# A change to a kernel

A Trainium2 kernel in Tile. Each change is traced through the code before it is run; then its result is given, and at the end why.

## The inputs

From the reference program:

~~~python
D_MODEL = 1024
BATCH = 1
SEQ = 512
DEPTH = 1
CTX_LEN = 256
GRID_W = 64
EPS = 1e-6
MIX_WIDTH = D_MODEL
GLA_WIDTH = MIX_WIDTH // 2
DIFF_WIDTH = MIX_WIDTH - GLA_WIDTH
GLA_HEADS = 4
GLA_DV = GLA_WIDTH // GLA_HEADS
GLA_DK = GLA_DV // 2
GLA_QK = GLA_HEADS * GLA_DK
GLA_GATE_RANK = 16
GLA_GATE_NORM = 16.0
GLA_CHUNK = 64
DIFF_HEADS = 4
DIFF_DV = DIFF_WIDTH // DIFF_HEADS
DIFF_DH = DIFF_DV // 2
ROPE_BASE = 10000.0
ROPE_AXIS_DIM = DIFF_DH // 2
Q_BLOCK = 128
FFN_HIDDEN = ((8 * D_MODEL // 3 + 255) // 256) * 256
IN_SIZES = (GLA_QK, GLA_QK, GLA_WIDTH, GLA_WIDTH, 2 * GLA_GATE_RANK, DIFF_WIDTH, DIFF_WIDTH, DIFF_WIDTH)
W_IN_COLS = sum(IN_SIZES)
CHUNK = 64
D_FF = 2816
A_HEADS = 8
A_HEAD_DIM = 64
A_Q_W = A_HEADS * A_HEAD_DIM
IDX_HEADS = 8
IDX_DIM = 64
TOPK_MAX = 256
B_HEADS = 8
QK_NOPE = 64
QK_ROPE = 32
V_DIM = 64
Q_LORA = 384
KV_LORA = 256
B_V_W = B_HEADS * V_DIM
ROPE_THETA = 10000.0
NUM_BUCKETS = 32
MAX_DISTANCE = 128
IN_COLS = sum(IN_SIZES_2)
def setup_inputs(seed=0):
    out = dict(first_inputs(seed))
    for name, value in second_inputs(seed + 1).items():
        if name != "x":
            out[name + "_2"] = value
    return out
def setup_inputs(seed=0):
    import zlib
    import numpy as np
    out = dict(_drawn_inputs(seed))
    spreads = {}
    factors = {'b_mod': 3.929,
     'norm1_g': 8.0,
     'gla_gate_bias': 8.0,
     'gla_norm_g': 8.0,
     'diff_q_norm_g': 8.0,
     'diff_k_norm_g': 8.0,
     'diff_lambda_q': 8.0,
     'diff_lambda_k': 8.0,
     'diff_norm_g': 36.022,
     'norm2_g': 8.0,
     'b_ada_2': 4.072,
     'g_ffn1_2': 8.0,
     'g_mix_2': 7.828,
     'g_cq_2': 8.0,
     'w_uq_2': 3.414,
     'g_ckv_2': 8.0,
     'w_uk_2': 3.861,
     'rel_bias_2': 20.722,
     'g_ffn2_2': 7.447}
    for name, (base, spread) in spreads.items():
        noise = np.random.default_rng([zlib.crc32(name.encode()), seed]).standard_normal(out[name].shape)
        drawn = base * np.exp(spread * noise) if base else spread * noise
        out[name] = __import__('jax').numpy.asarray(drawn.astype(out[name].dtype))
    for name, factor in factors.items():
        out[name] = (out[name] * factor).astype(out[name].dtype)
    return out
~~~

## The kernel

This version passes the check below. Parts that the changes do not touch are left out, as marked.

~~~python
from contextlib import ExitStack
from itertools import islice
import numpy as np
import concourse.bass as bass
import concourse.tile as tile
from concourse import mybir
from concourse._compat import with_exitstack
F32 = mybir.dt.float32
F32R = mybir.dt.float32r
BF16 = mybir.dt.bfloat16
I32 = mybir.dt.int32
U8 = mybir.dt.uint8
AF = mybir.ActivationFunctionType
ALU = mybir.AluOpType
AX = mybir.AxisListType
NT = 512
NCX = 256
KD = 8
EPS = 1e-6
BIG = 1.0e30
TAKEN = -3.0e38
LEVELS = (64, 32, 16, 8, 4, 2, 1)
GROUPS = ((0, 5), (5, 5), (10, 5), (15, 7))
NHID = 22
NA, NE, ND = 14, 4, 20
PG, PB, PC = 2, 4, 2
def _bucket_steps():
    n_at = list(range(0, 8)) + [8, 12, 16, 23, 32, 46, 64, 91]
    order, steps = [15], [-float(1 << 30)]
    for b in range(14, -1, -1):
        order.append(b)
        steps.append(-(n_at[b + 1] - 1.0))
    for b in range(1, 16):
        order.append(16 + b)
        steps.append(float(n_at[b]))
    return order, steps
def _constants():
    p = np.arange(128)
    cols = {}
    cols["ident"] = np.eye(128)
    perm = np.zeros((128, 128))
    perm[p, p ^ 16] = 1.0
    cols["perm"] = perm
    cols["dmask"] = (np.arange(32)[None, :] == (p % 32)[:, None]) * 1.0
    t = np.arange(NT)
    row, col = (t // 64).astype(np.float32), (t % 64).astype(np.float32)
    inv = (np.float32(10000.0) ** (-np.arange(16, dtype=np.float32) / np.float32(16))).astype(np.float32)
    f = np.arange(64)
    ang = (np.where((f // 32)[None, :] == 0, row[:, None], col[:, None]) * inv[f % 16][None, :]).astype(np.float32)
    sgn = np.where((f // 16) % 2 == 1, 1.0, -1.0)[None, :]
    tok = lambda a: a.reshape(4, 128, 64).transpose(1, 0, 2).reshape(128, 256)
    cols["cos"] = tok(np.cos(ang.astype(np.float64)))
    cols["sin"] = tok(np.sin(ang.astype(np.float64)) * sgn)
# ... lines 54 to 72 left out
    cols["chunkkey"] = ck
    return {k: np.ascontiguousarray(v, np.float32) for k, v in cols.items()}
_CONST_A = ("ident", "perm", "dmask", "freq", "steps", "q4mask")
def _feat(v):
    v = np.asarray(v)
    v = v.reshape(v.shape[:-1] + (v.shape[-1] // 128, 128))
    return np.moveaxis(v, -1, 0)
def _rows(w, kt):
    w = np.asarray(w)
    m = w.shape[1] // 128
    return np.ascontiguousarray(w.reshape(kt, 128, m, 128).transpose(2, 1, 0, 3)).reshape(m, 128, kt * 128)
def _modw(w):
    w = np.asarray(w)
    n = w.shape[1] // 1024
    return np.ascontiguousarray(w.reshape(8, 128, n, 8, 4, 32).transpose(2, 0, 1, 4, 3, 5)).reshape(n, 8, 128, 1024)
_SMALLS = (
    ("norm1_g", 8), ("norm2_g", 8), ("g_ffn1", 8), ("g_mix", 8), ("g_ffn2", 8), ("g_final", 8),
    ("b_mod", 48), ("b_ada", 72), ("gate_bias", 4), ("gla_norm", 1),
    ("diff_norm", 1), ("rb", 8), ("rb_prev", 8),
)
def pack(inp):
    g = {k: np.asarray(v) for k, v in inp.items()}
    out = {}
    out["xT"] = np.ascontiguousarray(g["x"][0].reshape(NT, 8, 128).transpose(2, 1, 0))
    out["ctxT"] = np.ascontiguousarray(g["ctx"][0].reshape(NCX, 8, 128).transpose(2, 1, 0))
    sm = {}
    out["c3"] = np.stack([_feat(g["c"][0]), _feat(g["c_ctx"]), _feat(g["c_2"][0])], axis=1).reshape(128, 24)
    for a, b in (("norm1_g", "norm1_g"), ("norm2_g", "norm2_g"), ("g_ffn1", "g_ffn1_2"), ("g_mix", "g_mix_2"),
                 ("g_ffn2", "g_ffn2_2"), ("b_mod", "b_mod"), ("b_ada", "b_ada_2")):
        sm[a] = _feat(g[b][0])
    out["g_lat"] = np.ascontiguousarray(np.broadcast_to(np.concatenate([g["g_cq_2"][0], g["g_ckv_2"][0]])[None], (128, 640)))
    sm["g_final"] = _feat(g["g_final_2"])
    sm["gate_bias"] = _feat(g["gla_gate_bias"][0].reshape(-1))
    sm["gla_norm"] = _feat(g["gla_norm_g"][0])
    swap = np.arange(64) ^ 16
    gq_, gk_ = g["diff_q_norm_g"][0], g["diff_k_norm_g"][0]
    lq, lk = (g[n][0].reshape(128) for n in ("diff_lambda_q", "diff_lambda_k"))
    out["diff_rows"] = np.ascontiguousarray(np.broadcast_to(np.concatenate([gq_, gq_[swap], gk_, gk_[swap], lq, lk])[None], (128, 512)))
    sm["diff_norm"] = _feat(g["diff_norm_g"][0])
    order, _ = _bucket_steps()
    rb = np.zeros((32, 8), np.float32)
    rp = np.zeros((32, 8), np.float32)
    for t in range(31):
        rb[t] = g["rel_bias_2"][order[t]]
        if t:
            rp[t] = g["rel_bias_2"][order[t - 1]]
    sm["rb"] = np.tile(rb, (4, 1))
    sm["rb_prev"] = np.tile(rp, (4, 1))
    out["smalls"] = np.ascontiguousarray(np.concatenate([sm[n].reshape(128, w) for n, w in _SMALLS], axis=1))
    cst = _constants()
    out["const_a"] = np.ascontiguousarray(np.concatenate([cst[n] for n in _CONST_A], axis=1))
    out["const_rope"] = np.ascontiguousarray(np.concatenate([cst["cos"], cst["sin"]], axis=1))
    out["const_gla"] = np.ascontiguousarray(np.concatenate([cst["levels"]], axis=1))
    out["const_seg"] = cst["seg"]
    out["const_chunk"] = np.ascontiguousarray(np.concatenate([cst["chunkrow"], cst["chunkkey"]], axis=1))
    out["pos"] = g["positions_2"].reshape(1, NT)
    out["w_mod"] = _modw(g["w_mod"][0][:, 2048:])
    w = g["w_mod"][0][:, :2048].reshape(8, 128, 2, 2, 512)
    out["w_mod0"] = np.ascontiguousarray(w.transpose(3, 0, 1, 2, 4)).reshape(2, 8, 128, 1024)
    out["w_ada"] = _modw(g["w_ada_2"][0])
    w = g["w_in"][0]
    gq, gk, gv, gr, gd, dq, dk, dv = np.split(w, np.cumsum([256, 256, 512, 512, 32, 512, 512])[:7], axis=1)
    out["w_fm"] = _rows(np.concatenate([gk, gq, gr], axis=1), 8)
    out["w_gd"] = np.ascontiguousarray(np.tile(gd.reshape(8, 128, 32).transpose(1, 0, 2), (1, 1, 4))).reshape(128, 1024)
    def tokw(v, per):
        kt, n = v.shape[0] // 128, v.shape[1]
        return np.ascontiguousarray(v.reshape(kt // per, per, 128, n).transpose(0, 2, 1, 3)).reshape(kt // per, 128, per * n)
    for nm, v in (("gv", gv), ("dq", dq), ("dk", dk), ("dv", dv)):
        out["w_" + nm] = tokw(v, 2)
    gu = np.zeros((2, 16, 2, 2, 128), np.float32)
    up = g["gla_gate_up"][0].reshape(2, 16, 2, 128)
    for z in range(2):
        gu[z, :, z] = up[z]
    out["gate_up"] = np.ascontiguousarray(gu.reshape(32, 4, 128).transpose(1, 0, 2)).reshape(128, 128)
    out["w_out"] = _rows(g["w_out"][0], 8)
    def ffn(a, b, name):
        t = _rows(a, 8)
        out[name + "_in"] = np.ascontiguousarray(t.reshape(2, NHID, 128, 1024).transpose(1, 2, 0, 3)).reshape(NHID, 128, 2048)
        for i, (k0, n) in enumerate(GROUPS):
            out[f"{name}_out{i}"] = _rows(b[k0 * 128:(k0 + n) * 128], n)
    ffn(g["w_ffn_in"][0], g["w_ffn_out"][0], "f0")
    ffn(g["w_ffn1_in_2"][0], g["w_ffn1_down_2"][0], "f1")
    ffn(g["w_ffn2_in_2"][0], g["w_ffn2_down_2"][0], "f2")
# ... lines 156 to 160 left out
    out["w_ckv"] = tokw(ckv, 4)
    uq = g["w_uq_2"][0].reshape(384, 8, 96)
    out["w_uq"] = _rows(np.concatenate([uq[:, :, 64:].reshape(384, 256), uq[:, :, :64].reshape(384, 512)], axis=1), 3)
    out["w_uk"] = _rows(g["w_uk_2"][0], 2)
    out["w_uv"] = tokw(g["w_uv_2"][0], 2)
# ... lines 166 to 170 left out
def kernel_body(ctx: ExitStack, tc: tile.TileContext, A: dict, out: bass.AP, dbg=None):
    nc = tc.nc
    V, SC, PE, GP = nc.vector, nc.scalar, nc.tensor, nc.gpsimd
    const = ctx.enter_context(tc.tile_pool(name="const", bufs=1))
    sp = ctx.enter_context(tc.tile_pool(name="s", bufs=1))
    sq_p = ctx.enter_context(tc.tile_pool(name="sq", bufs=5))
    wr = ctx.enter_context(tc.tile_pool(name="wr", bufs=3))
    wh = ctx.enter_context(tc.tile_pool(name="wh", bufs=8))
    wl = ctx.enter_context(tc.tile_pool(name="wl", bufs=8))
    dram = ctx.enter_context(tc.tile_pool(name="dram", bufs=1, space=bass.MemoryType.DRAM))
    tiny = ctx.enter_context(tc.tile_pool(name="tiny", bufs=10))
    ps_p = ctx.enter_context(tc.tile_pool(name="ps", bufs=1, space=bass.MemoryType.PSUM))
    def S(name, dt=F32):
        return sp.tile([128, 1024], dt, tag="a", name=name, bufs=NA)
    def E(name, dt=F32):
        return sp.tile([128, 1024], dt, tag="e", name=name, bufs=NE)
    def D(name, dt=F32):
        return sp.tile([128, 1024], dt, tag="d", name=name, bufs=ND)
    def SQ(name):
        return sq_p.tile([128, 256], F32, tag="sq", name=name)
    def T(name, n=4, dt=F32):
        t = tiny.tile([128, 16], dt, tag="t", name=name)
        return t[:, :n]
    def M(name, n=8):
        t = tiny.tile([128, 16], F32, tag="m", name=name, bufs=8)
        return t[:, :n]
    def G(name="g"):
        return ps_p.tile([128, 512], F32, tag="g", name=name, bufs=PG)
    def B(name="a"):
        return ps_p.tile([128, 512], F32, tag="b", name=name, bufs=PB)
    def C(name="c"):
        return ps_p.tile([128, 512], F32, tag="c", name=name, bufs=PC)
    def see(name, ap):
        if dbg is not None and name in dbg:
            nc.sync.dma_start(out=dbg[name], in_=ap)
    c3 = const.tile([128, 24], F32, name="c3")
    nc.sync.dma_start(out=c3, in_=A["c3"])
    widths = {"ident": 128, "perm": 128, "dmask": 32, "freq": 16, "steps": 1, "q4mask": 32}
    ca = const.tile([128, sum(widths.values())], F32, name="ca")
    nc.sync.dma_start(out=ca, in_=A["const_a"])
    cs, o = {}, 0
    for n in _CONST_A:
        cs[n] = ca[:, o:o + widths[n]]
        o += widths[n]
    ident = cs["ident"]
    smalls = const.tile([128, sum(w for _, w in _SMALLS)], F32, name="smalls")
    sm, o = {}, 0
    for n, w in _SMALLS:
        sm[n] = smalls[:, o:o + w]
        o += w
    xs = []
    def x_tiles(src, queue):
        xs[:] = [D(f"x{i}") for i in range(4)]
        for i in range(4):
            queue.dma_start(out=xs[i], in_=src[:, 2 * i:2 * i + 2, :])
    def xk(k):
        return xs[k // 2][:, (k % 2) * 512:(k % 2) * 512 + 512]
    nc.sync.dma_start(out=smalls, in_=A["smalls"])
    x_tiles(A["xT"], nc.sync)
    cT = [S(f"cT{i}") for i in range(2)]
    for i in range(2):
        nc.sync.dma_start(out=cT[i], in_=A["ctxT"][:, 4 * i:4 * i + 4, :])
    wm = {}
    def load_mod0(hq):
        for k in range(KD):
            wm[hq, k] = S("wm")
            nc.sync.dma_start(out=wm[hq, k], in_=A["w_mod0"][hq, k])
    load_mod0(0)
    ones = const.tile([128, 128], F32, name="ones")
    V.memset(ones, 1.0)
    csil = const.tile([128, 24], F32, name="csil")
    SC.activation(csil, c3, AF.Silu)
    modx = const.tile([128, 48], F32, name="modx")
    modc = const.tile([128, 16], F32, name="modc")
    mod2 = const.tile([128, 72], F32, name="mod2")
    def mod_raw(src):
        raw = wr.tile([128, 1024], F32, tag="raw", name="raw")
        nc.sync.dma_start(out=raw, in_=src)
        return raw
    def mod_close(ps, dst, bias):
        t = SQ("modt")
        q8 = lambda a: a.rearrange("p (q r) -> p q r", r=32)
        V.tensor_tensor(q8(t), q8(ps), cs["dmask"].unsqueeze(1).to_broadcast([128, 8, 32]), op=ALU.mult)
        r = T("modr", 8)
        V.tensor_reduce(r, q8(t), axis=AX.X, op=ALU.add)
        V.tensor_tensor(dst, r, bias, op=ALU.add)
    def mod_mm(p, lhsT, src, first, last):
        for g in range(4):
            PE.matmul(p[32 * g:32 * g + 32, :256], lhsT=lhsT, rhs=src[:, 256 * g:256 * g + 256],
                      start=first, stop=last, tile_position=(0, 32 * g))
    def mod_vec(src, ci, dst, bias, pool=False, late=0):
        acc = D("macc")
        for k in range(KD):
            raw = mod_raw(src[k])
            c = csil[:, ci * 8 + k:ci * 8 + k + 1]
            if pool:
                SC.activation(raw if k else acc, raw, AF.Copy, scale=c)
# ... lines 268 to 280 left out
        def __init__(self, tiles, width):
            self.tiles, self.width = tiles, width
        def __getitem__(self, key):
            i = key[1].start // self.width
            o = i * self.width
            return self.tiles[i][:, key[1].start - o:key[1].stop - o]
    def split_w(raw, n, eng=None):
        hi = wh.tile([128, 512], F32R, tag="hi", name="hi")
        lo = wl.tile([128, 512], F32R, tag="lo", name="lo")
        SC.copy(hi[:, :n], raw)
        (eng or V).tensor_tensor(lo[:, :n], raw, hi[:, :n].bitcast(F32), op=ALU.subtract)
        return hi, lo
    def load_raw(src, n):
        raw = wr.tile([128, 1024], F32, tag="raw", name="raw")
        nc.sync.dma_start(out=raw[:, :n], in_=src)
        return raw
    def load_w(src, n, eng=None, width=512, raw=None):
        raw = load_raw(src, n) if raw is None else raw
        ts = [split_w(raw[:, o:min(o + width, n)], min(width, n - o), eng) for o in range(0, n, width)]
        return tuple(Pieces(t, width) for t in zip(*ts))
    def mm3(ps, whi, wlo, xh, xl, first, last):
        PE.matmul(ps, lhsT=whi, rhs=xh, start=first, stop=False)
        PE.matmul(ps, lhsT=whi, rhs=xl, start=False, stop=False)
        PE.matmul(ps, lhsT=wlo, rhs=xh, start=False, stop=last)
    def mul(w, kt, ps, f, ks=None):
        hi, lo = w
        for k in ks or range(kt):
            c = slice(k * 128, k * 128 + 128)
            xh, xl = f(k)
            mm3(ps, hi[:, c], lo[:, c], xh, xl, k == 0, k == kt - 1)
    def half(f, hf):
        return lambda k: tuple(a[:, hf * 256:hf * 256 + 256] for a in f(k))
    def proj(src, kt, jobs, eng=None):
        w = load_w(src, kt * 128, eng)
        for ps, f in jobs:
            mul(w, kt, ps, f)
    def proj_halves(srcs, kt, outs, f):
        ws = [load_w(s, kt * 128) for s in srcs]
        for hf in range(2):
            for k in range(kt):
                c = slice(k * 128, k * 128 + 128)
                xh, xl = f(hf)(k)
                for (hi, lo), ps in zip(ws, outs):
                    mm3(ps[:, hf * 256:hf * 256 + 256], hi[:, c], lo[:, c], xh, xl, k == 0, k == kt - 1)
    lates = []
    def proj_tok(src, kt, per, n, toks, raw=None):
        us = [load_w(src[u], per * n, GP if u == 3 else None, 512, None if u else raw) for u in range(kt // per)]
        for f, evac in toks:
            ps = G("ptok")
            for k in range(kt):
                xh, xl = f(k)
                hi, lo = us[k // per]
                c = slice((k % per) * n, (k % per) * n + n)
                PE.matmul(ps[:, :n], lhsT=xh, rhs=hi[:, c], start=k == 0, stop=False)
                PE.matmul(ps[:, :n], lhsT=xh, rhs=lo[:, c], start=False, stop=False)
# ... lines 336 to 342 left out
    def emit(*gens):
        for g in gens:
            for _ in g:
                pass
    def chain(*gens):
        for g in gens:
            yield from g
    def step(g, n):
        for _ in islice(g, n):
            pass
    def pipeline(units, fill=None, n=0):
        live, units = [], iter(units)
# ... lines 355 to 366 left out
    def split(dst_hi, dst_lo, src):
        SC.copy(dst_hi, src)
        V.tensor_tensor(dst_lo, src, dst_hi.bitcast(F32), op=ALU.subtract)
    def rsq_cols(s, n, inv):
        h, y, t = T("rsh", n), T("rsy", n), T("rst", n)
        V.tensor_scalar(h, s, 0.5 * inv, 0.5 * EPS, op0=ALU.mult, op1=ALU.add)
        V.tensor_scalar(y.bitcast(I32), h.bitcast(I32), -0.5, 1593268703.0 - 2147483648.0, op0=ALU.mult, op1=ALU.add)
        for _ in range(3):
            for i in range(n):
                c = slice(i, i + 1)
                V.scalar_tensor_tensor(t[:, c], y[:, c], h[:, c], y[:, c], op0=ALU.mult, op1=ALU.mult)
            V.scalar_tensor_tensor(y, t, 1.5, y, op0=ALU.subtract, op1=ALU.mult)
        return y
    def rsq(v, n):
        y, t = T("rsy", n), T("rst", n)
        V.tensor_scalar(y.bitcast(I32), v.bitcast(I32), -0.5, 1597463007.0, op0=ALU.mult, op1=ALU.add)
        for _ in range(3):
            V.scalar_tensor_tensor(t, y, -0.5, y, op0=ALU.mult, op1=ALU.mult)
            V.tensor_tensor(t, t, v, op=ALU.mult)
            V.scalar_tensor_tensor(y, t, 1.5, y, op0=ALU.add, op1=ALU.mult)
        return y
    def add_square(acc, hf, k):
        t = SQ("nsq") if k else acc
        SC.activation(t, xh_(hf)(k), AF.Square)
        if k:
            V.tensor_tensor(acc, acc, t, op=ALU.add)
    def norm_factor(acc):
        ps = C("nps")
        for t in range(2):
            PE.matmul(ps[:, t:t + 1], lhsT=acc[:, t * 128:t * 128 + 128], rhs=ones[:, 0:1], start=True, stop=True)
        y = rsq_cols(ps[:, 0:2], 2, 1.0 / 1024)
        dg = SQ("ndg")
        V.tensor_tensor(dg.rearrange("p (t i) -> p t i", t=2), ident.unsqueeze(1).to_broadcast([128, 2, 128]),
                        y.unsqueeze(2).to_broadcast([128, 2, 128]), op=ALU.mult)
        pr = C("nbc")
        PE.matmul(pr[:, :256], lhsT=ones, rhs=dg, start=True, stop=True)
        return pr[:, :256]
    def modulated(ks, src, r, gs, sh, dst):
        for k in ks:
            hi, lo, *t = dst(k)
            t = t[0] if t else SQ("mt")
            V.scalar_tensor_tensor(t, src(k), gs[:, k:k + 1], r, op0=ALU.mult, op1=ALU.mult)
            SC.activation(hi, t, AF.Identity, bias=sh[:, k:k + 1])
            V.scalar_tensor_tensor(lo, t, sh[:, k:k + 1], hi.bitcast(F32), op0=ALU.add, op1=ALU.subtract)
    def gains(g, scale, name):
        t = const.tile([128, 8], F32, name=name)
        V.scalar_tensor_tensor(t, scale, 1.0, g, op0=ALU.add, op1=ALU.mult)
        return t
    def pair(t):
        return t[:, 0:512], t[:, 512:1024]
    def xh_(hf):
        return lambda k: xk(k)[:, hf * 256:hf * 256 + 256]
    def norm_x(g, scale, sh, name):
        h, gs = [], []
        def go(hf, acc):
            if not h:
                gs.append(gains(g, scale, name))
                h.extend(D(f"h{k}", F32R) for k in range(KD))
            r = norm_factor(acc)
            modulated(range(KD), xh_(hf), r, gs[0], sh, half(lambda k: pair(h[k]), hf))
        return (lambda k: pair(h[k])), go
    def add_out(ps, m, gate, hf=None):
        x = xk(m) if hf is None else xh_(hf)(m)
        V.scalar_tensor_tensor(x, ps, gate[:, m:m + 1], x, op0=ALU.mult, op1=ALU.add)
    def out_gemm(srcs, kt, f2, gate, after, halves=False, fill=0, last=None):
        if not halves:
            ms = range(4 if after is not None else KD)
            two = [(load_w(srcs[m], kt * 128), G("dn")) for m in range(2)]
            for ks in (range(kt - 1), range(kt - 1, kt)):
                for w, ps in two:
                    mul(w, kt, ps, f2(None), ks)
            for m in ms:
                if m < 2:
# ... lines 440 to 471 left out
    def by_half(f):
        return lambda hf: f if hf is None else half(f, hf)
    background = []
    def bg():
        while background:
            try:
                next(background[0])
                return
            except StopIteration:
                background.pop(0)
    def norm_f(g, scale, sh, name):
        N, tt, misc_ = {}, {}, []
        def go(hf, acc):
            if not misc_:
                misc_.append(gains(g, scale, name))
                dsh = const.tile([128, 4], F32, name=name + "d")
                V.tensor_tensor(dsh, sh[:, 4:8], sh[:, 0:4], op=ALU.subtract)
                misc_.append(dsh)
            for kh in range(2):
                tt[kh, hf] = S(f"tt{kh}{hf}")
                N[kh, hf] = [D(f"hq{kh}{hf}", F32R) for _ in range(2)]
            r = norm_factor(acc)
            def dst(k):
                c = slice((k % 4) * 256, (k % 4) * 256 + 256)
                hi, lo = N[k // 4, hf]
                return hi[:, c], lo[:, c], tt[k // 4, hf][:, c]
            modulated(range(KD), xh_(hf), r, misc_[0], sh, dst)
        def combine():
            dsh = misc_[1]
            c = lambda j: slice(j * 256, j * 256 + 256)
            t11, t12, t21, t22 = tt[0, 0], tt[0, 1], tt[1, 0], tt[1, 1]
            def done(key, t, eng):
                hi, lo = N[key] = [S("hs", F32R) for _ in range(2)]
                SC.copy(hi, t)
                eng.tensor_tensor(lo, t, hi.bitcast(F32), op=ALU.subtract)
# ... lines 507 to 517 left out
        def f(hf):
            def at_(k):
                c = slice((k % 4) * 256, (k % 4) * 256 + 256)
                return tuple(a[:, c] for a in N[k // 4, hf])
            return at_
        return (N, f, combine), go
    def ffn(name, h, gate, after, fill=1, before=None):
        N, f, combine = h
        src = lambda i, x: A[name + "_in"][i][:, x * 1024:x * 1024 + 1024]
        def prep(i):
            a, b, n = S("wga"), S("wup"), S("wsum")
            nc.sync.dma_start(out=b, in_=src(i, 1))
            nc.sync.dma_start(out=a, in_=src(i, 0))
            q0, q1 = slice(0, 512), slice(512, 1024)
            GP.tensor_tensor(n[:, q0], b[:, q0], b[:, q1], op=ALU.add)
            GP.tensor_tensor(n[:, q1], n[:, q0], a[:, q0], op=ALU.subtract)
# ... lines 534 to 540 left out
        def part(ps, w, key):
            (hi, lo), (xh, xl) = w, N[key]
            for k in range(4):
                cw, cx = slice(k * 128, k * 128 + 128), slice(k * 256, k * 256 + 256)
                mm3(ps, hi[:, cw], lo[:, cw], xh[:, cx], xl[:, cx], k == 0, k == 3)
        def seven(w):
            X, Y, W, Z = G("p15"), B("p24"), G("p63"), B("p7")
# ... lines 548 to 569 left out
        def close(u, g_, up):
            V.tensor_tensor(u[:, 0:512], g_, up, op=ALU.mult)
            hd = D("hid", F32R)
            SC.copy(hd[:, 0:512], u[:, 0:512])
            GP.tensor_tensor(hd[:, 512:1024], u[:, 0:512], hd[:, 0:512].bitcast(F32), op=ALU.subtract)
            return hd
# ... lines 576 to 598 left out
    gs_c = const.tile([128, 8], F32, name="gs_c")
    gs_1 = const.tile([128, 8], F32, name="gs_1")
# ... lines 601 to 603 left out
    def hc_k(k):
        b = (k % 2) * 512
        return hcp[k // 2][:, b:b + 256], hcp[k // 2][:, b + 256:b + 512]
    def squares(ts, width, names):
        a = names[0]
        for i, t in enumerate(ts):
            d = names[i] if i < len(names) else names[1 + (i - 1) % (len(names) - 1)]
            SC.activation(d, t, AF.Square)
            if i:
                V.tensor_tensor(a, a, d, op=ALU.add)
        w = 512
        while w >= width:
            V.tensor_tensor(a[:, 0:w], a[:, 0:w], a[:, w:2 * w], op=ALU.add)
            w //= 2
        return a
    def rms(a, n, bank):
        ps = G("nps")
        for t in range(n):
            PE.matmul(ps[:, t:t + 1], lhsT=a[:, t * 128:t * 128 + 128], rhs=ones[:, 0:1], start=True, stop=True)
        y = rsq_cols(ps[:, 0:n], n, 1.0 / 1024)
        dg = S("ndg")[:, 0:n * 128]
        V.tensor_tensor(dg.rearrange("p (t i) -> p t i", t=n), ident.unsqueeze(1).to_broadcast([128, n, 128]),
                        y.unsqueeze(2).to_broadcast([128, n, 128]), op=ALU.mult)
        pr = bank("nbc")[:, 0:n * 128]
        PE.matmul(pr, lhsT=ones, rhs=dg, start=True, stop=True)
        return pr
    pr = rms(squares(xs, 512, [E("sq0") for _ in range(4)]), 4, C)
    prc = rms(squares(cT, 256, [S("sqc") for _ in range(2)]), 2, C)
    for t in xs:
        q = t.rearrange("p (k i) -> p k i", i=512)
        V.tensor_tensor(q, q, pr.unsqueeze(1).to_broadcast([128, 2, 512]), op=ALU.mult)
    rc = SQ("rc")
    SC.copy(rc, prc)
    for t in cT:
        q = t.rearrange("p (k i) -> p k i", i=256)
        GP.tensor_tensor(q, q, rc.unsqueeze(1).to_broadcast([128, 4, 256]), op=ALU.mult)
    first_w = []
    for src in (A["w_gd"], A["w_fm"][0], A["w_fm"][1]):
        first_w.append(E("fw"))
        nc.sync.dma_start(out=first_w[-1], in_=src)
    load_mod0(1)
    first_w = [load_w(None, 1024, e, raw=raw) for e, raw in zip((GP, V, GP), first_w)]
    fx = [B() for _ in range(3)]
    fc = [C() for _ in range(2)]
    jobs = [(0, fx[0], hx_k), (0, fc[0][:, :NCX], hc_k), (1, fx[1], hx_k), (1, fc[1][:, :NCX], hc_k), (2, fx[2], hx_k)]
    def first_products(ks, js):
        for m, ps, f in js:
            mul(first_w[m], KD, ps, f, ks)
    def mod0(hq):
        pm = G("modp")
        for k in range(KD):
            for g in range(4):
                PE.matmul(pm[32 * g:32 * g + 2, 0:256], lhsT=csil[:, k:16:8], rhs=wm[hq, k][:, g * 256:g * 256 + 256],
                          start=k == 0, stop=k == KD - 1, tile_position=(0, 32 * g))
        return pm
    pm = mod0(0)
    for hq in range(2):
        row = S("mrow")
        for g in range(4):
            (SC.copy if g % 2 else V.tensor_copy)(row[0:2, g * 256:g * 256 + 256], pm[32 * g:32 * g + 2, 0:256])
        if hq:
            gq_w = [wr.tile([128, 1024], F32, tag="raw", name="raw") for _ in range(3)]
            for t, src in zip(gq_w, (A["w_fm"][2], A["w_fm"][3], A["w_gv"][0])):
                V.tensor_copy(t[0:1, 0:1], row[0:1, 0:1])
                nc.sync.dma_start(out=t, in_=src)
        pt = G("mrT")
        for i in range(8):
            PE.transpose(pt[:, 2 * i:2 * i + 2], row[0:2, i * 128:i * 128 + 128], ident[0:2, 0:2])
        q4 = slice(hq * 4, hq * 4 + 4)
        v2 = lambda t: t.rearrange("p (v q) -> p v q", q=8)[:, :, q4]
        p4 = pt[:, 0:16].rearrange("p (v q c) -> p c v q", v=2, c=2)
        for ci, m, gs in ((0, modx[:, 0:16], gs_1), (1, modc, gs_c)):
            V.tensor_tensor(v2(m[:, 0:16]), p4[:, ci], v2(sm["b_mod"][:, 0:16]), op=ALU.add)
            V.scalar_tensor_tensor(gs[:, q4], m[:, 8 + hq * 4:12 + hq * 4], 1.0, sm["norm1_g"][:, q4], op0=ALU.add, op1=ALU.mult)
        ks = range(hq * 4, hq * 4 + 4)
        for k in ks:
            for j, (t, gs, m, (hi, lo)) in enumerate(((xk(k), gs_1, modx, hx_k(k)),
                                                      (cT[k // 4][:, (k % 4) * 256:(k % 4) * 256 + 256], gs_c, modc, hc_k(k)))):
                if (k + j) % 2:
                    SC.activation(t, t, AF.Identity, scale=gs[:, k:k + 1], bias=m[:, k:k + 1])
                else:
                    V.tensor_scalar(t, t, gs[:, k:k + 1], m[:, k:k + 1], op0=ALU.mult, op1=ALU.add)
                split(hi, lo, t)
        if hq == 0:
            first_products(ks, jobs[:3])
            pm = mod0(1)
            first_products(ks, jobs[3:])
        else:
            first_products(ks, jobs)
    gup = S("gup")[:, 0:128]
    nc.scalar.dma_start(out=gup, in_=A["gate_up"])
    c4 = lambda t: t.rearrange("p (c i) -> p c i", i=128)
    gdn = S("gdn")
    SC.copy(gdn[:, 0:512], fx[0])
    SC.copy(gdn[:, 512:768], fc[0][:, :NCX])
    seg = S("seg")
    nc.scalar.dma_start(out=seg[:, 0:512], in_=A["const_seg"])
    V.memset(seg[:, 512:768], 1.0)
    nbias = const.tile([128, 4], F32, name="nbias")
    V.tensor_scalar(nbias, sm["gate_bias"], -1.0, None, op0=ALU.mult)
    ga = [S(f"ga{i}") for i in range(3)]
    gu = [S(f"gu{i}") for i in range(3)]
    for n, a in ((512, 0), (256, 512)):
        pss = [B("gt") for _ in range(4)]
        for zi, ps in enumerate(pss):
            r = slice(32 * zi, 32 * zi + 32)
            PE.matmul(ps[:, :n], lhsT=gup[r], rhs=gdn[r, a:a + n], start=True, stop=True, tile_position=(32 * zi, 0))
        for zi, ps in enumerate(pss):
            ti, c0 = (2, zi * 256) if a else (zi // 2, (zi % 2) * 512)
            SC.activation(gu[ti][:, c0:c0 + n], ps[:, :n], AF.Identity, scale=-1.0, bias=nbias[:, zi:zi + 1])
    for t, u in zip(ga, gu):
        V.tensor_scalar(t, u, 30.0, None, op0=ALU.min)
    for t in ga:
# ... lines 717 to 720 left out
        V.tensor_tensor(u, u, t, op=ALU.max)
    cf, eb, cec = S("cf"), S("eb"), S("cec")
    tb = const.tile([128, 8], F32, name="tb")
    for p in range(2):
        c = slice(p * 512, p * 512 + 512)
        V.tensor_tensor_scan(cf[:, c], seg[:, 0:512], gu[0][:, c], 0.0, op0=ALU.mult, op1=ALU.add)
        V.tensor_tensor_scan(eb[:, c], seg[:, 0:512], gu[1][:, c], 0.0, op0=ALU.mult, op1=ALU.add)
        for z in range(2):
            c = slice(z * 512 + p * 256, z * 512 + p * 256 + 256)
            V.tensor_tensor_scan(cec[:, c], seg[:, 512:768], gu[2][:, c], 0.0, op0=ALU.mult, op1=ALU.add)
    V.tensor_copy(tb, c4(eb)[:, :, 127])
    V.tensor_tensor(eb, eb, gu[1], op=ALU.subtract)
# ... lines 733 to 745 left out
    def tok_k(t):
        if t < 2:
            return lambda k: tuple(a[:, t * 128:t * 128 + 128] for a in hc_k(k))
        return lambda k: tuple(a[:, (t - 2) * 128:(t - 2) * 128 + 128] for a in hx_k(k))
    def tok_store(dst):
        def put(t):
            return lambda ps: SC.copy(dst[t // 2][:, (t % 2) * 512:(t % 2) * 512 + 512], ps)
        return [(tok_k(t), put(t)) for t in range(6)]
# ... lines 754 to 757 left out
    dec = const.tile([128, 16], F32, name="dec")
# ... lines 759 to 761 left out
    def state(srcs, prev, a, dst):
# ... lines 763 to 765 left out
        for k_ap, _ in srcs:
            for p in range(2):
                PE.transpose(ps[:, i * 128:i * 128 + 128], k_ap(p), ident)
                i += 1
        SC.copy(kk[:, :i * 128], ps[:, :i * 128])
# ... lines 771 to 775 left out
        for p in range(2):
            for e in range(2):
                r = slice(64 * e, 64 * e + 64)
                s_ap = ps[r, p * 256 + e * 128:p * 256 + e * 128 + 128]
                d_ap = dst[r, p * 128:p * 128 + 128]
# ... lines 781 to 784 left out
    def states():
# ... lines 786 to 788 left out
        for p in range(2):
            c = slice(p * 256, p * 256 + 256)
            V.tensor_scalar(w[:, c], cec[:, c], -1.0, cec[:, p * 256 + 255:p * 256 + 256], op0=ALU.mult, op1=ALU.add)
        SC.activation(w[:, 0:512], w[:, 0:512], AF.Exp, scale=-1.0 / 16)
        SC.activation(w[:, 512:1024], cec[:, 512:1024], AF.Exp, scale=-1.0 / 16)
        for z in range(2):
            c = slice(z * 512, z * 512 + 512)
            V.tensor_tensor(w[:, c], gkc[:, 0:512], w[:, c], op=ALU.mult)
        for z in range(2):
# ... lines 798 to 802 left out
        V.tensor_tensor(c4(kx[0]), cl_b, c4(cf), op=ALU.subtract)
# ... lines 804 to 815 left out
    lev = const.tile([128, 896], U8, name="lev")
# ... lines 817 to 819 left out
    at = [S(f"at{i}") for i in range(2)]
    def block(e, cp, i):
        j, p = divmod(i, 2)
        ch = 2 * cp + j
        return slice(64 * e, 64 * e + 64), slice(p * 512 + ch * 128, p * 512 + ch * 128 + 128), (p, ch)
    def level(li, h):
        if h:
# ... lines 827 to 858 left out
    def levels():
        for li, h in enumerate(LEVELS + (0,)):
            level(li, h)
            yield
# ... lines 863 to 866 left out
        V.tensor_tensor(qf, qf, gq, op=ALU.mult)
        V.tensor_tensor(c4(qb), tb_b, c4(eb), op=ALU.subtract)
        SC.activation(qb, qb, AF.Exp, scale=-1.0 / 16)
        V.tensor_tensor(qb, qb, gq, op=ALU.mult)
# ... lines 871 to 894 left out
    dng = const.tile([128, 2], F32, name="dng")
    V.tensor_scalar(dng[:, 0:1], sm["diff_norm"], 0.8, None, op0=ALU.mult)
    V.tensor_scalar(dng[:, 1:2], sm["gla_norm"], 0.5, None, op0=ALU.mult)
    rope0, rope = S("rope0"), S("rope")
    nc.scalar.dma_start(out=rope0[:, 0:512], in_=A["const_rope"])
    nc.scalar.dma_start(out=rope0[:, 512:1024], in_=A["diff_rows"])
    gqk, lamq, lamk = rope0[:, 512:768], rope0[:, 768:896], rope0[:, 896:1024]
    lam = const.tile([128, 4], F32, name="lam")
# ... lines 903 to 940 left out
    def flip(a):
        pt = B("dnT")
        for hd in range(4):
            PE.transpose(pt[:, hd * 128:hd * 128 + 128], a[:, hd * 128:hd * 128 + 128], ident)
        return pt
    rows = lambda c: (slice(64 * c, 64 * c + 64), slice(64 - 64 * c, 128 - 64 * c))
    K2 = [{}, {}]
    def put_k(t):
        def go(ps):
            a = normed(ps, 1, t, 1.0)
            def late():
                pt = flip(a)
                i = 2 if t < 2 else (t - 2) // 2
                for c in range(2):
                    r = rows(c)[0]
                    if t % 2 == 0:
                        K2[c][i] = D(f"k2{c}{i}", F32R)
                    d = K2[c][i].rearrange("p (h k) -> p h k", h=4)[:, :, (t % 2) * 128:(t % 2) * 128 + 128]
                    SC.copy(d[0:64], c4(pt[r]))
                    V.tensor_tensor(d[64:128], c4(pt[r]), d[0:64].bitcast(F32), op=ALU.subtract)
# ... lines 961 to 963 left out
    def put_q(t):
        def go(ps):
            if t % 2 == 0:
                qn.append(D("qn"))
            normed(ps, 0, t, 0.125, qn_t(t - 2))
        return go
    def stack_q(qt):
        pt = flip(qn_t(qt))
        Q = [S(f"q2{c}", F32R) for c in range(2)]
        for c in range(2):
            r = rows(c)[0]
            SC.copy(Q[c][0:64, 0:512], pt[r])
            SC.copy(Q[c][64:128, 0:512], pt[r])
            V.tensor_tensor(Q[c][0:64, 512:1024], pt[r], Q[c][0:64, 0:512].bitcast(F32), op=ALU.subtract)
        return Q
# ... lines 979 to 982 left out
    def gr_proj():
        gr.extend(S(f"gr{i}") for i in range(2))
        for m in range(4):
            ps = G()
            proj(A["w_fm"][4 + m], KD, [(ps, hx_k)], GP)
            SC.copy(gr[m // 2][:, (m % 2) * 512:(m % 2) * 512 + 512], ps)
            yield
    def mod_1(v, pool=False):
        return mod_vec(A["w_mod"][v], 0, modx[:, 16 + 8 * v:24 + 8 * v], sm["b_mod"][:, 16 + 8 * v:24 + 8 * v], pool, 1)
    mods = chain(*(mod_1(v, True) for v in range(4)))
    fill = chain(proj_tok(A["w_gv"], KD, 2, 512, tok_store(gv), gq_w[2]), proj_tok(A["w_dv"], KD, 2, 512, tok_store(dv)))
# ... lines 994 to 1009 left out
    def tile_of(ts, q, x):
        if x not in ts[q // 2]:
            ts[q // 2][x] = D("mx", F32R)
        return ts[q // 2][x].rearrange("p (h i) -> p h i", h=4)[:, :, (q % 2) * 128:(q % 2) * 128 + 128]
    Qs, po_, fac_ = {}, {}, {}
    def unit(qt, hd):
        if hd == 0:
            if qt == 0:
                Qs[0] = stack_q(0)
            fac_[qt] = tiny.tile([128, 16], F32, tag="f", name="dfac", bufs=2)
# ... lines 1020 to 1023 left out
        for c in range(2):
            for i in range(3):
                d = sx[c][:, i * 256:i * 256 + 256] if i < 2 else sc[:, c * 256:c * 256 + 256]
                for x, r in enumerate((slice(0, 128), slice(0, 64))):
                    PE.matmul(d, lhsT=Q2[c][r, x * 512 + hd * 128:x * 512 + hd * 128 + 128],
                              rhs=K2[c][i][r, hd * 256:hd * 256 + 256], start=x == 0, stop=x == 1)
# ... lines 1030 to 1076 left out
        pt = G("doT")
        for hd in range(4):
            PE.transpose(pt[:, hd * 128:hd * 128 + 128], od[:, hd * 128:hd * 128 + 128], ident)
        SC.activation(tile_of(dmx, qt, 0), c4(pt), AF.Copy, scale=dng[:, 0:1])
# ... lines 1081 to 1100 left out
    def mk(hf):
        def f(k):
            ts = gmx if k < 4 else dmx
            return tuple(ts[hf][x][:, (k % 4) * 256:(k % 4) * 256 + 256] for x in range(2))
        return f
    hpi = const.tile([128, 1], F32, name="hpi")
    crow = const.tile([128, 192], BF16, name="crow")
    first = const.tile([128, 2], F32, name="first")
    dl = const.tile([128, 8], F32, name="dl")
    co = const.tile([128, 3, 32], BF16, name="co")
# ... lines 1111 to 1193 left out
    gt1, gt2, gt3 = (const.tile([128, 8], F32, name=f"hg{i}") for i in range(3))
    V.tensor_scalar(gt1, mod2[:, 16:24], 0.5, None, op0=ALU.mult)
    h2_k, go = norm_x(sm["g_mix"], mod2[:, 32:40], mod2[:, 24:32], "gs_4")
    def keep():
        for n, cols in (("rot2", ((0, 1024),)), ("rel", ((128, 256), (512, 1024)))):
            t = S(n)
            for a, b in cols:
                nc.scalar.dma_start(out=t[:, a:b], in_=tabs[n][:, a:b])
            tabs[n] = t
# ... lines 1203 to 1205 left out
    spill = dram.tile([128, KD, NT], F32, name="spill")
    for i in range(4):
        nc.scalar.dma_start(out=spill[:, 2 * i:2 * i + 2, :], in_=xs[i])
    def stack(ps, scale, hi_ap, lo_ap):
        SC.activation(hi_ap, ps, AF.Copy, scale=scale)
        V.scalar_tensor_tensor(lo_ap, ps, scale, hi_ap.bitcast(F32), op0=ALU.mult, op1=ALU.subtract)
# ... lines 1212 to 1227 left out
    pt = C("mT")
# ... lines 1229 to 1232 left out
    wi = const.tile([128, 32], F32, name="wi")
# ... lines 1234 to 1273 left out
    def rotate(src, rws, dst):
        ps = C("rt")
        PE.matmul(ps, lhsT=cs["perm"], rhs=src, start=True, stop=True)
        t = E("rtt")
        V.tensor_tensor(t[rws, 0:512], ps[rws], rot2[rws, 512:1024], op=ALU.mult)
        V.tensor_tensor(t[rws, 512:1024], src[rws], rot2[rws, 0:512], op=ALU.mult)
        V.tensor_tensor(dst, t[rws, 0:512], t[rws, 512:1024], op=ALU.add)
# ... lines 1281 to 1316 left out
    def lat_proj(src, kt, f2):
        w = load_w(src, kt * 128)
        ps = G("lp")
        for hf in range(2):
            mul(w, kt, ps[:, hf * 256:hf * 256 + 256], f2(hf))
        return ps
# ... lines 1323 to 1347 left out
        kp = E("kp")
# ... lines 1349 to 1376 left out
    def gates():
        for m in range(KD):
            sigs[m] = S("sig")
            for z in range(2):
                ps = G("gl")
                proj(A["w2"][11 + 8 * z + m], KD, [(ps, h2_k)], GP if m < 4 else None)
                SC.activation(sigs[m][:, z * 512:z * 512 + 512], ps, AF.Tanh, scale=0.5)
                yield
# ... lines 1385 to 1390 left out
    def softmax(ps, e, pool):
        mx = M("mx")
        V.tensor_reduce(mx[:, 0:1], ps, axis=AX.X, op=ALU.max, negate=True)
        SC.activation(e, ps, AF.Exp, bias=mx[:, 0:1], accum_out=mx[:, 2:3])
        V.reciprocal(mx[:, 3:4], mx[:, 2:3])
        if pool:
            GP.tensor_tensor(e, e, mx[:, 3:4].to_broadcast([128, e.shape[1]]), op=ALU.mult)
        else:
            V.tensor_scalar(e, e, mx[:, 3:4], None, op0=ALU.mult)
# ... lines 1400 to 1433 left out
    def mix_fill():
        some = islice(gate, 6)
        for i in range(19):
            step(pick, 2)
            if i % 3 == 2:
                step(some, 1)
            yield
# ... lines 1441 to 1495 left out
    def spread(n, gap):
        for i in range(99):
            if i % gap == 0 and i // gap < n:
                step(gate, 1)
            yield
# ... lines 1501 to 1537 left out
def kernel(**inputs):
    import concourse.bacc as bacc
    from concourse.bass_utils import run_bass_kernel_spmd
    arrays = {f"in_{k}_dram": v for k, v in pack(inputs).items()}
    nc = bacc.Bacc("TRN2", target_bir_lowering=False, num_devices=1)
    aps = {k[3:-5]: nc.dram_tensor(k, v.shape, mybir.dt.from_np(v.dtype), kind="ExternalInput").ap() for k, v in arrays.items()}
    out = nc.dram_tensor("out_0_dram", (KD, 128, NT), F32, kind="ExternalOutput").ap()
    with tile.TileContext(nc) as tc:
        kernel_body(tc, aps, out)
    r = run_bass_kernel_spmd(nc, [arrays], core_ids=[0])
    y = r.results[0]["out_0_dram"]
    return np.ascontiguousarray(y.reshape(1, KD * 128, NT).transpose(0, 2, 1))
~~~

## The check

Each version is built for the chip and then run in the instruction-level simulator with its race detector on. The run must end, and the outputs must be finite and agree with the reference within bounds. A version can fail by a data race, a semaphore race, a deadlock, NaN or inf, wrong values, a read of memory that it has not written, or a refusal by the build. The simulator fills memory that was never written with NaN and refuses most reads of bytes that still belong to an earlier tile. Tile gives a tile its slot at its first write; tiles of one tag take their slots in the order in which the code first writes them, while other ready work may be reordered; a deadlock over slots is found when the kernel is built.

## Change 1, to the kernel above

~~~diff
--- before.py
+++ after.py
@@ -127,8 +127,8 @@
     out["const_chunk"] = np.ascontiguousarray(np.concatenate([cst["chunkrow"], cst["chunkkey"]], axis=1))
     out["pos"] = g["positions_2"].reshape(1, NT)
     out["w_mod"] = _modw(g["w_mod"][0][:, 2048:])
-    w = g["w_mod"][0][:, :2048].reshape(8, 128, 2, 2, 512)
-    out["w_mod0"] = np.ascontiguousarray(w.transpose(3, 0, 1, 2, 4)).reshape(2, 8, 128, 1024)
+    w = g["w_mod"][0][:, :2048].reshape(4, 2, 128, 2, 4, 256)
+    out["w_mod0"] = np.ascontiguousarray(w.transpose(4, 0, 2, 1, 3, 5)).reshape(4, 4, 128, 1024)
     out["w_ada"] = _modw(g["w_ada_2"][0])
     w = g["w_in"][0]
     gq, gk, gv, gr, gd, dq, dk, dv = np.split(w, np.cumsum([256, 256, 512, 512, 32, 512, 512])[:7], axis=1)
@@ -231,10 +231,10 @@
     for i in range(2):
         nc.sync.dma_start(out=cT[i], in_=A["ctxT"][:, 4 * i:4 * i + 4, :])
     wm = {}
-    def load_mod0(hq):
-        for k in range(KD):
-            wm[hq, k] = S("wm")
-            nc.sync.dma_start(out=wm[hq, k], in_=A["w_mod0"][hq, k])
+    def load_mod0(q):
+        for kp in range(4):
+            wm[q, kp] = S("wm")
+            nc.sync.dma_start(out=wm[q, kp], in_=A["w_mod0"][q, kp])
     load_mod0(0)
     ones = const.tile([128, 128], F32, name="ones")
     V.memset(ones, 1.0)
@@ -649,33 +649,38 @@
     def first_products(ks, js):
         for m, ps, f in js:
             mul(first_w[m], KD, ps, f, ks)
-    def mod0(hq):
+    def mod0(q):
         pm = G("modp")
-        for k in range(KD):
+        for kp in range(4):
             for g in range(4):
-                PE.matmul(pm[32 * g:32 * g + 2, 0:256], lhsT=csil[:, k:16:8], rhs=wm[hq, k][:, g * 256:g * 256 + 256],
-                          start=k == 0, stop=k == KD - 1, tile_position=(0, 32 * g))
+                k = 2 * kp + g // 2
+                PE.matmul(pm[32 * g:32 * g + 2, 0:256], lhsT=csil[:, k:16:8], rhs=wm[q, kp][:, g * 256:g * 256 + 256],
+                          start=kp == 0, stop=kp == 3, tile_position=(0, 32 * g))
         return pm
     pm = mod0(0)
-    for hq in range(2):
+    for q in range(4):
         row = S("mrow")
+        if q < 2:
+            load_mod0(q + 2)
         for g in range(4):
             (SC.copy if g % 2 else V.tensor_copy)(row[0:2, g * 256:g * 256 + 256], pm[32 * g:32 * g + 2, 0:256])
-        if hq:
+        if q == 3:
             gq_w = [wr.tile([128, 1024], F32, tag="raw", name="raw") for _ in range(3)]
             for t, src in zip(gq_w, (A["w_fm"][2], A["w_fm"][3], A["w_gv"][0])):
                 V.tensor_copy(t[0:1, 0:1], row[0:1, 0:1])
                 nc.sync.dma_start(out=t, in_=src)
         pt = G("mrT")
-        for i in range(8):
-            PE.transpose(pt[:, 2 * i:2 * i + 2], row[0:2, i * 128:i * 128 + 128], ident[0:2, 0:2])
-        q4 = slice(hq * 4, hq * 4 + 4)
-        v2 = lambda t: t.rearrange("p (v q) -> p v q", q=8)[:, :, q4]
-        p4 = pt[:, 0:16].rearrange("p (v q c) -> p c v q", v=2, c=2)
+        for i in range(4):
+            for par in range(2):
+                PE.matmul(pt[:, 2 * i:2 * i + 2], lhsT=row[0:2, par * 512 + i * 128:par * 512 + i * 128 + 128],
+                          rhs=ident[0:2, 0:2], start=par == 0, stop=par == 1)
+        q2 = slice(q * 2, q * 2 + 2)
+        v2 = lambda t: t.rearrange("p (v q) -> p v q", q=8)[:, :, q2]
+        p4 = pt[:, 0:8].rearrange("p (v q c) -> p c v q", v=2, c=2)
         for ci, m, gs in ((0, modx[:, 0:16], gs_1), (1, modc, gs_c)):
             V.tensor_tensor(v2(m[:, 0:16]), p4[:, ci], v2(sm["b_mod"][:, 0:16]), op=ALU.add)
-            V.scalar_tensor_tensor(gs[:, q4], m[:, 8 + hq * 4:12 + hq * 4], 1.0, sm["norm1_g"][:, q4], op0=ALU.add, op1=ALU.mult)
-        ks = range(hq * 4, hq * 4 + 4)
+            V.scalar_tensor_tensor(gs[:, q2], m[:, 8 + q * 2:10 + q * 2], 1.0, sm["norm1_g"][:, q2], op0=ALU.add, op1=ALU.mult)
+        ks = range(q * 2, q * 2 + 2)
         for k in ks:
             for j, (t, gs, m, (hi, lo)) in enumerate(((xk(k), gs_1, modx, hx_k(k)),
                                                       (cT[k // 4][:, (k % 4) * 256:(k % 4) * 256 + 256], gs_c, modc, hc_k(k)))):
@@ -684,12 +689,10 @@
                 else:
                     V.tensor_scalar(t, t, gs[:, k:k + 1], m[:, k:k + 1], op0=ALU.mult, op1=ALU.add)
                 split(hi, lo, t)
-        if hq == 0:
-            first_products(ks, jobs[:3])
-            pm = mod0(1)
-            first_products(ks, jobs[3:])
-        else:
-            first_products(ks, jobs)
+        first_products(ks, jobs[:3])
+        if q < 3:
+            pm = mod0(q + 1)
+        first_products(ks, jobs[3:])
     gup = S("gup")[:, 0:128]
     nc.scalar.dma_start(out=gup, in_=A["gate_up"])
     c4 = lambda t: t.rearrange("p (c i) -> p c i", i=128)
~~~

### Trace

1. The hunks in order.
- `pack`: `w_mod0` changes from shape (2, 8, 128, 1024) to (4, 4, 128, 1024).
- `load_mod0`: four tag "a" tiles `wm[q, kp]` per call instead of eight.
- `mod0`: 16 matmuls into `pm` (tag "g"), `k = 2 * kp + g // 2`, flags taken from `kp`.
- Loop head: four trips; `load_mod0(q + 2)` for q < 2; the `gq_w` loads move to q == 3.
- `pt` (tag "g"): eight transposes become four pairs of accumulating matmuls; `q2`, `p4`, `ks` are two chunks wide.
- Loop tail: `mod0(q + 1)` sits between `jobs[:3]` and `jobs[3:]`.

2. Layout. The reshape (4, 2, 128, 2, 4, 256) has axes (kp, par, p, v, q, c). The row is (2kp+par)·128+p and the column is v·1024+q·256+c. The transpose (4, 0, 2, 1, 3, 5) gives (q, kp, p, par, v, c), so the free offset is par·512+v·256+c. Column block g is par = g//2, v = g%2. This matches `k = 2 * kp + g // 2`: kp=0, g=2 gives k=1; kp=3, g=3 gives k=7. `csil[:, k:16:8]` takes columns k and k+8, that is c and c_ctx.

3. Do the four groups in `pm` clear each other's bits? Group g writes partitions 32g..32g+1, one quadrant each, with `start=kp == 0`. The Trainium skill, "PSUM — Partial Sum Buffer", states that the start flag clears bits only over the bank and the quadrants written, so the four groups are independent. It also allows different column tiles to write one bank at once. All four use row position 0. Quadrant g ends with the sum over kp for (par, v).

4. The new matmuls into `pt`. `row[0:2, g*256...]` covers columns 0..1023 in the order par·512+v·256+c. For i = 2v+j the slice `par * 512 + i * 128` is v·256+j·128 inside the par half; the last one (par=1, i=3) is 896..1023. `lhsT` is [2,128] and `rhs=ident[0:2, 0:2]`, both fp32 in SBUF at partition 0. The output is [128,2] fp32 in PSUM, with out[m,c] = row[c,m].
Does pair i+1 spoil pair i? Its start clears the bits of the whole bank, but pair i has already issued `stop=par == 1`, matmuls complete in program order, and only bits are cleared, not data. Columns 0..7 are written, and `pt[:, 0:8]` reads exactly those. par=0 overwrites and par=1 adds, which restores the sum over all eight k.

5. Index use. Column 2i+c = 4v+2j+c fits `"p (v q c)"` with v=2, c=2. `v2` selects columns v·8+2q+j, and the feature chunk is (q·256+j·128)/128 = 2q+j. `m[:, 8 + q * 2:10 + q * 2]` is the v=1 part, written one line above. For q=3 this is 14:16 and `gs[:, 6:8]`. `ks` runs (0,1), (2,3), (4,5), (6,7), so each `mul` sees `k == 0` once and `k == kt - 1` once. `fx` (three "b" tiles) and `fc` (two "c" tiles) each hold their own bank, so the interleaved `pm` and `pt` groups do not touch their bits.

6. Tag "g" has `PG = 2`. First-write order: the two `nps`, pm0, pt0, pm1, pt1, pm2, pt2, pm3, pt3. pt0 needs one free slot while pm0 is read by the `row` copies. pm1 needs pm0 released (copies of trip 0). pt1 needs pt0 released (the `tensor_tensor` reads of trip 0). Every wait points to earlier code.

7. Tag "a" has `NA = 14`. Order of first writes: cT0, cT1, wm0×4, sqc×2, two `ndg`, wm1×4. That is 14 tiles; the `sqc` and `ndg` tiles are released once `rms` is done, leaving 10 long-lived. The code order puts the `ndg` of `xs` before `sqc`, which does not change the count. Lines 601 to 603, which define `hcp` and `hx_k`, are left out, so their tag cannot be read. The bound from the passing code: there cT (2), wm0 (8) and wm1 (8) were written before the first `row`, with wm0 released by `mod0(0)`. At that `row`, 2+8+1 = 11 tiles were live, with the `hcp` tiles first written after it. So any unseen long-lived share X satisfies at least 2+X+1 ≤ 14, and wm1 waited on PE progress there.

8. Trip q=0. `row = S("mrow")` is declared before `load_mod0(2)`, but its first write comes after, so wm2×4 take slots first. Live before `mod0(0)` ends: cT 2, wm0 4, wm1 4, wm2 4 = 14. Can `row` starve? It needs one slot, and wm0 is released when `mod0(0)` finishes. `mod0(0)` depends only on `csil`, wm0 and a "g" slot, all earlier in the order. After that 10 are live and row0 makes 11. wm2 may wait for `ndg`/`sqc`, whose readers precede it in the code and need nothing later.

9. Trip q=1. `mod0(1)` was issued in trip 0 after `jobs[:3]` and releases wm1. Live: cT 2, wm2 4, wm3 4, row1 = 11, row0 having been released by pt0. If the four `hcp` tiles (`k // 2`) were tag "a": trip 0 holds cT, wm1, wm2 = 10, plus row0 and `hcp[0]` = 12. Trip 1 holds cT, wm2, wm3 = 10, plus `hcp[0]`, row1 and `hcp[1]` = 13. Trip 2 holds at most 2+4+3+1 = 10. If the eight `hx` tiles were also tag "a", the passing code would have needed 8 (wm1) + 1 (cT1) + 4 + 2 = 15 slots before `mod0(1)`, since `jobs[:3]` precede it. That exceeds 14, so that case is excluded. The peak stays within 14.

10. Sync queue. The wm2 loads follow wm1 and the `first_w` loads. A wm3 load can block on a slot until `mod0(1)` ends at the latest, but of the `wm` loads `mod0(1)` needs only wm1, which was issued earlier. The `gq_w` DMAs at q=3 follow `V.tensor_copy(t[0:1, 0:1], row[0:1, 0:1])`, which reads row3 after its g=0 copy. `first_w` uses `E` tiles as raw, so the three "raw" slots are free. `wm[2, *]` and `wm[3, *]` are written in trips 0 and 1, before `mod0(2)` in trip 1 and `mod0(3)` in trip 2. `load_mod0(1)` still precedes the loop.

11. The `pm` copies alternate VectorE and ScalarE over different quadrants, each waiting on tile dependencies for the whole group. The removed `if hq == 0` branch carried no explicit waits; it set the order of the jobs and the place of `mod0(1)`.

12. Weighing. The indices, the PSUM flags and the reads all close. The riskiest new access is the accumulating pairs in one bank of `pt`, closed by `start=par == 0, stop=par == 1` with `par` as the inner loop. Next is slot pressure on tag "a", which peaks at 14 and is relieved by `mod0(0)`. The fp32 identity matmul adds at most a small rounding difference. The forecast is a pass.

Verdict before the run: it passes the check (chance of passing: 85 in 100).

### Result

The version passed the check.

## Why change 1 passed

A near version deadlocked:

~~~text
DeadlockException: Deadlock detected!
Tile mrow_281 (needed by I-282, InstTensorCopy from kernel.py::665) is waiting for a slot of tag 'a' of pool 's' (bufs=14); all of that tag's slots are held by cT0_95, cT1_96, wm_211, wm_213, wm_215, wm_217, wm_219, wm_221, wm_223, wm_225, wm_227, wm_229, wm_231, wm_233.
If the tiles on a line above must be live at the same time, raise bufs= for their tag or give some of them another tag.
  line 1547, in kernel: with tile.TileContext(nc) as tc:
~~~

From that version to this one:

~~~diff
--- before.py
+++ after.py
@@ -642,6 +642,5 @@
         first_w.append(E("fw"))
         nc.sync.dma_start(out=first_w[-1], in_=src)
-    for q in range(1, 4):
-        load_mod0(q)
+    load_mod0(1)
     first_w = [load_w(None, 1024, e, raw=raw) for e, raw in zip((GP, V, GP), first_w)]
     fx = [B() for _ in range(3)]
@@ -662,4 +661,6 @@
     for q in range(4):
         row = S("mrow")
+        if q < 2:
+            load_mod0(q + 2)
         for g in range(4):
             (SC.copy if g % 2 else V.tensor_copy)(row[0:2, g * 256:g * 256 + 256], pm[32 * g:32 * g + 2, 0:256])
~~~

The tight place is tag "a" (`NA = 14`). The near version loaded all of `w_mod0` before the loop (`for q in range(1, 4): load_mod0(q)`). Tile gives one tag's slots in the code's order of first writes, so `mrow` came after all sixteen `wm` tiles. `mod0(0)` frees four. The message lists the two `cT` tiles and twelve `wm`, numbered 211 to 233 in one run, far after `cT1_96`, which fits q = 1 to 3: 2 + 12 = 14. `mod0(1)` would free four more, but its `pm` is a tag "g" tile first written after the `pt` of trip 0, whose matmuls read `row`, so it cannot be moved ahead. The build found this deadlock, so no program resulted.

This version keeps `load_mod0(1)` before the loop and spreads the rest with `if q < 2: load_mod0(q + 2)`. Ahead of the first `row` stand cT and wm0 to wm2, 14 long-lived tiles; `mod0(0)` needs nothing later and leaves 10. In trip 1, wm3 and `row` need only wm1 and the first `row` released, both by work issued in trip 0: 2 + 4 + 4 + 1 = 11. The slot rule comes from the check, the count from the code and the message.

The pairs in `pt` hold by the Trainium skill, "PSUM — Partial Sum Buffer": a start clears bits, not data, and `par` is the inner loop. Not run on a chip.

The trace in hindsight. The forecast was right. Step 8 decided it: `row` is first written after wm2, 14 slots are full, and `mod0(0)` frees four without needing later work. The near run shows the same count failing with four more `wm` tiles ahead. One inference in step 9 does not follow: it excludes tag "a" for the `hx` tiles because `jobs[:3]` precede `mod0(1)` in the code, yet other ready work may be reordered, and it does not treat the case of the `hx` tiles alone in tag "a". Steps 7 and 9 rested on left-out lines (the tags of `hcp` and the `hx` tiles) and bounded them by argument from the passing kernel; the successful build settles that doubt. The pass also settles, in the simulator, the rounding doubt of step 12 about the fp32 identity matmul.

To carry over. When weight loads into a shared tag are moved or regrouped, list the tag's tiles in order of first write and count, at each short-lived tile, how many slots are held by tiles whose last reader is issued after it. Those of them whose last reader cannot be moved ahead of the short-lived tile must stay below `bufs` in number.
